# A change to a kernel

A Trainium2 kernel in raw Bass for eight cores. Each change is traced through the code before it is run; then its result is given, and at the end why.

## The inputs

From the reference program:

~~~python
D_MODEL = 2048
BATCH = 1
SEQ = 512
DEPTH = 1
CHUNK = 64
MIX_WIDTH = D_MODEL
HG_HEADS = 8
HG_HEAD_DIM = 128
HG_WIDTH = HG_HEADS * HG_HEAD_DIM
ATT_HEADS = 8
ATT_HEAD_DIM = 128
ATT_WIDTH = ATT_HEADS * ATT_HEAD_DIM
LEFT_CHUNKS = 8
BAND = (LEFT_CHUNKS + 1) * CHUNK
REL_CLIP = 128
D_FF = 5632
CONV_WIDTH = 3
PLE_DIM = 256
EPS = 1e-6
IN_SPLITS = (HG_WIDTH, HG_WIDTH, HG_WIDTH, HG_WIDTH, ATT_WIDTH, ATT_WIDTH, ATT_WIDTH)
IN_COLS = sum(IN_SPLITS)
kernel_name = "hybrid_hgrn2_chunkattn_convffn_ple"
_drawn_inputs = setup_inputs
def setup_inputs(seed: int = 0) -> dict:
    key = jax.random.key(seed)
    ks = jax.random.split(key, 20)
    f32 = jnp.float32
    nrm = lambda k, shape, s: jax.random.normal(k, shape, f32) * s
    return {
        "x": nrm(ks[0], (BATCH, SEQ, D_MODEL), 1.0),
        "p": nrm(ks[1], (DEPTH, BATCH, SEQ, PLE_DIM), 1.0),
        "norm_mix": 1.0 + nrm(ks[2], (DEPTH, D_MODEL), 0.02),
        "w_in": nrm(ks[3], (DEPTH, D_MODEL, IN_COLS), D_MODEL ** -0.5),
        "lb_logits": nrm(ks[4], (DEPTH + 1, HG_WIDTH), 0.5),
        "hg_norm": 1.0 + nrm(ks[5], (DEPTH, HG_HEAD_DIM), 0.02),
        "rel_bias": nrm(ks[6], (DEPTH, ATT_HEADS, 2 * REL_CLIP + 1), 0.5),
        "w_out": nrm(ks[7], (DEPTH, MIX_WIDTH, D_MODEL), MIX_WIDTH ** -0.5),
        "norm_ffn": 1.0 + nrm(ks[8], (DEPTH, D_MODEL), 0.02),
        "w_up": nrm(ks[9], (DEPTH, D_MODEL, 2 * D_FF), D_MODEL ** -0.5),
        "conv_w": nrm(ks[10], (DEPTH, CONV_WIDTH, 2 * D_FF), CONV_WIDTH ** -0.5),
        "conv_b": nrm(ks[11], (DEPTH, 2 * D_FF), 0.02),
        "w_down": nrm(ks[12], (DEPTH, D_FF, D_MODEL), D_FF ** -0.5),
        "norm_ple": 1.0 + nrm(ks[13], (DEPTH, D_MODEL), 0.02),
        "w_ple_gate": nrm(ks[14], (DEPTH, D_MODEL, D_MODEL), D_MODEL ** -0.5),
        "w_ple_proj": nrm(ks[15], (DEPTH, PLE_DIM, D_MODEL), PLE_DIM ** -0.5),
        "final_norm": 1.0 + nrm(ks[16], (D_MODEL,), 0.02),
    }
def setup_inputs(seed=0):
    import zlib
    import numpy as np
    out = dict(_drawn_inputs(seed))
    spreads = {}
    factors = {'norm_mix': 4.549,
     'hg_norm': 5.919,
     'norm_ffn': 12.469,
     'conv_b': 12.382,
     'norm_ple': 200.0,
     'final_norm': 24.528,
     'p': 8.0,
     'w_ple_gate': 8.0,
     'w_ple_proj': 8.0}
    for name, (base, spread) in spreads.items():
        noise = np.random.default_rng([zlib.crc32(name.encode()), seed]).standard_normal(out[name].shape)
        drawn = base * np.exp(spread * noise) if base else spread * noise
        out[name] = __import__('jax').numpy.asarray(drawn.astype(out[name].dtype))
    for name, factor in factors.items():
        out[name] = (out[name] * factor).astype(out[name].dtype)
    return out
~~~

## The kernel

This version passes the check below. Parts that the changes do not touch are left out, as marked.

~~~python
from contextlib import ExitStack
import concourse.bass as bass
from concourse import mybir
F32 = mybir.dt.float32
F32R = mybir.dt.float32r
U32 = mybir.dt.uint32
ALU = mybir.AluOpType
ACT = mybir.ActivationFunctionType
AX = mybir.AxisListType
CORES = 8
P = 128
S = 512
D = 2048
KT = D // P
HEADS = 8
OWN = S // CORES
HALO = 2
T = OWN + HALO
ST = S // P
HIST = S - P
Q0 = P - T
FFT = 5632 // P
PK = 2
EPS = 1e-6
LOWEST = -3.3895314e38
LEVELS = 8
GH = 4
POOL_SQ = list(range(0, KT, 2))
ACT_SQ = list(range(1, KT, 2))
SQ_AFTER = [5, 12]
RING = 4
QUARTERS = 8
MORE = QUARTERS + 1
NEXT = [12, 0, 1, 4, 5, 2, 6, 7, 3, 8, 9, 10, 11]
EARLY = 3
UW = 2048
HW = UW // 2
NSPLIT = 4
AHEAD = NSPLIT - 1
DC = D // S
UC = FFT // 4
OWN_PARTS = [("AQ", 0), ("AQ", 1), ("OG", 0), ("OG", 1), ("RQ", 0), ("RQ", 1)]
OF = []
_own = [(_kind, _c, _k) for _kind, _c in OWN_PARTS for _k in range(8)]
for (_kind, _h), _follow in zip([(_kind, _h) for _kind in "KF" for _h in range(HEADS)],
                                [(0, 0), (0, 4), (4, 0)] + [(2, 2), (3, 2), (2, 3)] * 2 + [(2, 2), (3, 2), (3, 0)] + [(0, 0)] * 4):
    for _k in range(2):
        OF.append((_kind, _h, _k))
        OF += [_own.pop(0) for _ in range(_follow[_k])]
assert not _own
for _kind, _count, _halves in [
        ("V", 4, 8),
        ("O", DC, KT // 2),
        ("U", 2 * UC, KT // 2),
        ("D", DC, FFT // 2),
        ("G", DC, KT // 2)]:
# ... lines 57 to 60 left out
FIRST, LAST = {}, {}
for _n, (_kind, _c, _) in enumerate(OF):
    FIRST.setdefault((_kind, _c), _n)
    LAST[_kind, _c] = _n
HALVES = len(OF)
SHARED = FIRST["E", 0]
MIXER = FIRST["O", 0]
def step_after(n, us):
    left = us
    while left > 0:
        n += 1
        left -= 5.2 if OF[n][0] in "KFV" else 1.4
    return n
OWN_TURNS = [(kind, step_after(LAST[kind, c], 1.0), c) for kind, c in OWN_PARTS]
RQ_AT = OWN_PARTS.index(("RQ", 0))
AQ_T = [at for kind, at, _ in OWN_TURNS if kind == "AQ"]
SC_AT, PT_AT = [], []
for _h in range(HEADS):
    SC_AT.append(max([LAST["K", _h] + 2, AQ_T[_h // GH] + 1] + [x + 2 for x in SC_AT[-1:]]))
    PT_AT.append(max([step_after(SC_AT[-1], 3.5)] + [x + 1 for x in PT_AT[-1:]]))
LEVEL_AT = [LAST["F", 3] + 2, LAST["F", 7] + 2]
HIST_AT = [LEVEL_AT[0] + LEVELS + 1, LEVEL_AT[1] + LEVELS]
LB_AT = LAST["K", 0] + 10
REC_AT = [LAST["V", 0] + 2, LAST["V", 1] + 2]
ATT_AT = [LAST["V", 2] + 2, LAST["V", 3] + 2]
H_SQUARED = [LAST["O", DC - 1] + 4, LAST["D", DC - 1] + 1]
H_TURN = {}
for _r, _kind in enumerate("OD"):
    for _c in range(DC):
        H_TURN[LAST[_kind, _c] + (3 if _c < DC - 1 else 2)] = (_r, _c)
assert LEVEL_AT[0] + LEVELS <= LEVEL_AT[1] and LEVEL_AT[1] + LEVELS <= REC_AT[0]
LOW_DVE = 3 * HW // 4
def level_offset(m):
    return 1024 - 1024 // m
def odd_blocks(ap, m):
    return ap.rearrange("p (b two m) -> p b two m", two=2, m=m)[:, :, 1, :]
def build(nc, xT, x_own, gains, w_all, lb_logits, hg_gain, bias_rows, halo_flag, conv, pT, masks, eye,
          gain_rows, outT):
    with ExitStack() as ctx:
        def sem(name):
            return ctx.enter_context(nc.semaphore(name))
        cursor = [(nc.sbuf_base + 63) // 64 * 64]
        def put(name, shape, dt=F32):
            size = 4
            for d in shape[1:]:
                size *= d
            off = cursor[0]
            cursor[0] += (size + 31) // 32 * 32
            return nc.alloc_sbuf_tensor_at(name, shape, dt, offset=off)
        ring = [put(f"ring{i}", [P, UW]) for i in range(RING)]
        w_hi = [put(f"w_hi{i}", [P, HW], F32R) for i in range(NSPLIT)]
        w_lo = [put(f"w_lo{i}", [P, HW], F32R) for i in range(NSPLIT)]
# ... lines 113 to 116 left out
        ones = put("ones", [P, P])
# ... lines 118 to 132 left out
        rstd = put("rstd", [P, S])
# ... lines 134 to 140 left out
        cursor[0] -= 4 * KT * T
        n_hi = put("n_hi", [P, KT, T], F32R)
        score_at = cursor[0]
        sq = [put(f"sq{i}", [P, S]) for i in range(3)]
        sq_sum = [put(f"sq_sum{i}", [P, S]) for i in range(2)]
        cursor[0] = score_at
        own_tok = [put(f"own_tok{i}", [P, S]) for i in range(2)]
        cursor[0] = score_at
# ... lines 149 to 195 left out
        xs = put("xs", [P, KT, S])
# ... lines 197 to 222 left out
        a_hi = put("a_hi", [P, KT, S], F32R)
        a_lo = put("a_lo", [P, KT, S], F32R)
# ... lines 225 to 230 left out
        assert cursor[0] <= nc.sbuf_usable_end, (cursor[0], nc.sbuf_usable_end)
        bank = [ctx.enter_context(nc.psum_tensor(f"bank{i}", [P, S], F32)) for i in range(8)]
        unit_in = [sem(f"unit_in{i}") for i in range(RING + MORE + EARLY)]
        first_in = [sem(f"first_in{i}") for i in range(4)]
        last_in_half = [sem(f"last_in_half{i}") for i in range(2)]
        x_in = [sem(f"x_in{i}") for i in range(8)]
        gain_in = sem("gain_in")
# ... lines 238 to 240 left out
        consts = sem("consts")
        nh_ready = sem("nh_ready")
        nl_ready = sem("nl_ready")
        sq_ready = [sem("sq_ready_pool"), sem("sq_ready_act")]
        sq_added = [sem("sq_added_pool"), sem("sq_added_dve")]
        ms_done = sem("ms_done")
        root_ready = sem("root_ready")
        rstd_ready = sem("rstd_ready")
        hi_ready = sem("hi_ready")
        lo_ready = sem("lo_ready")
        lo_pool = sem("lo_pool")
        half_done = sem("half_done")
        tile_read = sem("tile_read")
# ... lines 254 to 265 left out
        pt_copied = sem("pt_copied")
# ... lines 267 to 315 left out
        slot_of, load_of, before = [], [], []
# ... lines 317 to 327 left out
            slot_of.append(i)
            last_in[i] = u
        def landed(n):
            if n < 4:
                return first_in[n], 16
            if n >= HALVES - 2:
                return last_in_half[n - HALVES + 2], 16
            return unit_in[slot_of[n // 2]], 16 * (load_of[n // 2] - (slot_of[n // 2] < 2))
        def raw(n):
            at = n % 2 * HW
            return ring[slot_of[n // 2]][:, at:at + HW]
        def row_gain(c):
            return (gain_row, late_row)[c // 2][0:OWN, c % 2 * S:c % 2 * S + S]
        block = ctx.enter_context(nc.Block())
        @block.sync
        def _(sp):
            def load_x(i):
                sp.dma_start(xs[:, 2 * i:2 * i + 2, :], xT[:, 2 * i:2 * i + 2, :]).then_inc(x_in[i], 16)
            def load_half(n):
                sp.dma_start(raw(n), w_all[n // 2][:, n % 2 * HW:n % 2 * HW + HW]).then_inc(landed(n)[0], 16)
            load_x(0)
            load_half(0)
            for i in range(1, 4):
                load_x(i)
            load_half(1)
            for i in range(4, 8):
                load_x(i)
            load_half(2)
            load_half(3)
            for u in range(2, HALVES // 2):
                if before[u] is not None:
                    sp.wait_ge(lo_ready, 2 * before[u] + 2)
                    if 2 * before[u] >= SHARED:
                        sp.wait_ge(lo_pool, 2 * before[u] + 2 - SHARED)
                elif slot_of[u] >= RING + QUARTERS:
                    sp.wait_ge(y_ready, 2)
                elif u >= RING:
                    sp.wait_ge(half_done, FIRST["V", 3] + 2 * ((slot_of[u] - RING) // 2) + 2)
                if u == HALVES // 2 - 1:
                    load_half(2 * u)
                    load_half(2 * u + 1)
                else:
                    sp.dma_start(ring[slot_of[u]][:], w_all[u]).then_inc(unit_in[slot_of[u]], 16)
            for i in range(DC):
                cols = slice(S * i, S * i + S)
                sp.wait_ge(*((res_act, i + 1) if i < 2 else (res_dve, i - 1)))
                sp.dma_start(outT[:, cols], h[0:OWN, cols]).then_inc(stored, 16)
            sp.wait_ge(stored, 16 * DC)
        @block.gpsimd
        def _(pool):
            nc.gpsimd.memset(ones[:], 1.0)
            nc.gpsimd.memset(eps[:], EPS).then_inc(consts, 1)
            nc.gpsimd.memset(sq_sum[0][:], 0.0).then_inc(sq_added[0], 1)
            for i, m in enumerate(POOL_SQ):
                pool.wait_ge(x_in[m // 2], 16)
                pool.wait_ge(sq_added[0], i + 1)
                nc.gpsimd.tensor_tensor(sq[0][:], xs[:, m, :], xs[:, m, :], ALU.mult).then_inc(sq_ready[0], 1)
                pool.wait_ge(sq_ready[0], i + 1)
                nc.gpsimd.tensor_tensor(sq_sum[0][:], sq_sum[0][:], sq[0][:], ALU.add).then_inc(sq_added[0], 1)
            for j in range(2 * UC):
                c, half = divmod(j, 2)
                t0, t1, t2 = (tap[half][i][:] for i in range(3))
                at = 4 * j
                pool.wait_ge(taps_ready, j + 1)
                nc.gpsimd.tensor_tensor(t1, t1, t0, ALU.add)
                nc.gpsimd.tensor_tensor(t2, t2, conv_c[:, at:at + 4, 3:4].to_broadcast([P, 4, OWN]),
                                        ALU.add).then_inc(pool_steps, 1)
                pool.wait_ge(pool_steps, j + 1)
                nc.gpsimd.tensor_tensor(t2, t2, t1, ALU.add).then_inc(conv_ready, 1)
                if half:
                    pool.wait_ge(conv_ready, j + 1)
                    pool.wait_ge(silu_done, c + 1)
                    if c:
                        pool.wait_ge(fl_ready, c)
                    nc.gpsimd.tensor_tensor(f_tmp[:], silu[:], t2, ALU.mult).then_inc(f_ready, 1)
                    pool.wait_ge(fh_ready, c + 1)
                    nc.gpsimd.tensor_tensor(f_both[:, 4 * c:4 * c + 4, OWN:], f_tmp[:],
                                            f_both[:, 4 * c:4 * c + 4, 0:OWN].bitcast(F32), ALU.subtract).then_inc(fl_ready, 1)
            for n in range(SHARED, HALVES + 4):
                if n == FIRST["G", 1]:
                    pool.wait_ge(row_in, 16)
                    pool.wait_ge(half_done, LAST["D", DC - 1] + 1)
                    pool.wait_ge(lo_pool, n - SHARED)
                    nc.gpsimd.tensor_copy(late_row[0:OWN, :], gain_row[OWN:2 * OWN, :]).then_inc(row_moved, 1)
                    pool.wait_ge(row_moved, 1)
                for c in range(DC - 1):
                    if n == LAST["G", c] + 12:
                        cols = slice(S * c, S * c + S)
                        pool.wait_ge(row_in, 16)
                        if c == DC - 2:
                            pool.wait_ge(row_moved, 1)
                        pool.wait_ge(h_ready, 2 * DC + c + 1)
                        nc.gpsimd.tensor_tensor(out_row[c][0:OWN, :], h[0:OWN, cols], row_gain(c),
                                                ALU.mult).then_inc(row_applied, 1)
                if n < HALVES:
                    pool.wait_ge(hi_ready, n + 1)
                    nc.gpsimd.tensor_tensor(w_lo[n % NSPLIT][:, LOW_DVE:], raw(n)[:, LOW_DVE:],
                                            w_hi[n % NSPLIT][:, LOW_DVE:].bitcast(F32), ALU.subtract).then_inc(lo_pool, 1)
        @block.scalar
        def _(act):
            def high(n):
                act.wait_ge(*landed(n))
                if n >= NSPLIT:
                    act.wait_ge(half_done, n - NSPLIT + 1)
                nc.scalar.activation(w_hi[n % NSPLIT][:], raw(n), ACT.Copy).then_inc(hi_ready, 1)
            def square(m):
                i = ACT_SQ.index(m)
                if i >= 2:
                    act.wait_ge(sq_added[1], i)
                nc.scalar.activation(sq[1 + i % 2][:], xs[:, m, :], ACT.Square).then_inc(sq_ready[1], 1)
            def copy_own(i, kind, c):
                act.wait_ge(half_done, LAST[kind, c] + 1)
                if i == 0:
                    act.wait_ge(rstd_ready, 1)
                if i >= 2:
                    act.wait_ge(own_turned, i - 1)
                nc.scalar.activation(own_tok[i % 2][0:T, :], bank[2 + i % 2][0:T, :], ACT.Copy,
                                     scale=tok_rstd[0:T, ST:ST + 1]).then_inc(own_copied, 1)
# ... lines 446 to 456 left out
            def exponent(hd):
                act.wait_ge(sc_max, hd + 1)
                b = hd % 2
                nc.scalar.activation(prob[b][0:T, :], prob[b][0:T, :], ACT.Exp, bias=neg_max[0:T, b:b + 1],
                                     accum_out=row_sum[0:T, b:b + 1]).then_inc(sc_exp, 1)
            def copy_prob(hd):
                act.wait_ge(pt_done, hd + 1)
                nc.scalar.activation(prob_t[:, hd, :, :].rearrange("p j t -> p (j t)"), bank[5][:, 0:ST * T],
                                     ACT.Copy).then_inc(pt_copied, 1)
# ... lines 466 to 484 left out
            def square_o(g):
                act.wait_ge(hg_og, g + 1)
                nc.scalar.activation(o_sq[:, 0:GH * T], bank[6][:, 0:GH * T], ACT.Square).then_inc(hg_sq, 1)
            def root_o(g):
                act.wait_ge(hg_ms, g + 1)
                nc.scalar.activation(o_rs[:, 0:GH * T], bank[7][:, 0:GH * T], ACT.Sqrt, bias=eps[:],
                                     scale=1.0 / P).then_inc(hg_root, 1)
# ... lines 492 to 497 left out
            def y_high(i):
                act.wait_ge(*((y_ready, i + 1) if i < 2 else (y_att, i - 1)))
                nc.scalar.activation(y_hi[:, GH * i:GH * i + GH, :], y[:, GH * i:GH * i + GH, :],
                                     ACT.Copy).then_inc(yh_ready, 1)
            def square_h(r, c, tokens):
                act.wait_ge(h_ready, DC * r + c + 1)
                nc.scalar.activation(h_sq[0:tokens, :], h[0:tokens, S * c:S * c + S], ACT.Square,
                                     accum_out=ssq[0:tokens, r, c:c + 1]).then_inc(h_squared, 1)
            def root_h(r, tokens):
                act.wait_ge(h_summed, r + 1)
                nc.scalar.activation(h_root[0:tokens, r:r + 1], ss[0:tokens, r:r + 1], ACT.Sqrt, bias=eps[0:tokens, :],
                                     scale=1.0 / D).then_inc(root_ready, 1)
            def stream_high(r, c):
                act.wait_ge(nf_ready, DC * r + c + 1)
                tiles = slice(4 * c, 4 * c + 4)
                dst = n_both[:, tiles, 0:OWN] if r else n_hi[:, tiles, :]
                nc.scalar.activation(dst, n_f[:, tiles, 0:OWN if r else T], ACT.Copy).then_inc(n_high, 1)
# ... lines 515 to 522 left out
            def silu_gate(c):
                act.wait_ge(conv_ready, 2 * c + 1)
                if c:
                    act.wait_ge(f_ready, c)
                nc.scalar.activation(silu[:], tap[0][2][:], ACT.Silu).then_inc(silu_done, 1)
            def f_high(c):
                act.wait_ge(f_ready, c + 1)
                nc.scalar.activation(f_both[:, 4 * c:4 * c + 4, 0:OWN], f_tmp[:], ACT.Copy).then_inc(fh_ready, 1)
            def upper_gate(c):
                act.wait_ge(half_done, LAST["G", c] + 1)
                if c >= 2:
                    act.wait_ge(h_ready, 2 * DC + c - 1)
                nc.scalar.activation(g_sig[c % 2][0:OWN, :], bank[4 + c][OWN:2 * OWN, :], ACT.Copy).then_inc(gu_ready, 1)
# ... lines 536 to 547 left out
            act.dma_start(gain[:], gains).then_inc(gain_in, 16)
            act.wait_ge(consts, 1)
            nc.scalar.activation(tok_root[:, 0:1], eps[:], ACT.Copy)
            act.wait_ge(gain_in, 16)
            for m in range(KT):
                if m % 2 == 0:
                    act.wait_ge(x_in[m // 2], 16)
                nc.scalar.activation(a_hi[:, m, :], xs[:, m, :], ACT.Copy,
                                     scale=gain[:, 0, m:m + 1]).then_inc(nh_ready, 1)
                if m == 1:
                    high(0)
                if m == 9:
                    high(1)
                if m in SQ_AFTER:
                    square(ACT_SQ[SQ_AFTER.index(m)])
            high(2)
            for m in ACT_SQ[len(SQ_AFTER):]:
                square(m)
            high(3)
            act.dma_start(ident[:], eye).then_inc(const_in, 16)
            act.dma_start(lbl[:], lb_logits).then_inc(const_in, 16)
            act.dma_start(hgn[:], hg_gain).then_inc(const_in, 16)
            act.dma_start(flag[:], halo_flag).then_inc(const_in, 16)
            act.dma_start(mask[:], masks).then_inc(const_in, 16)
            act.dma_start(p_own[:], pT).then_inc(const_in, 16)
            act.dma_start(bias[0:T], bias_rows).then_inc(const_in, 16)
            act.dma_start(conv_c[:], conv).then_inc(const_in, 16)
            high(4)
            high(5)
            high(6)
            act.wait_ge(ms_done, 1)
            nc.scalar.activation(root[:], bank[7][:], ACT.Sqrt, bias=eps[:], scale=1.0 / D)
# ... lines 580 to 661 left out
        def _(dve):
            steps = [0]
            def step(inst):
                steps[0] += 1
                inst.then_inc(dve_steps, 1)
            def settle():
                dve.wait_ge(dve_steps, steps[0])
            def low(n):
                dve.wait_ge(hi_ready, n + 1)
                cols = slice(0, LOW_DVE if n >= SHARED else HW)
                nc.vector.tensor_tensor(w_lo[n % NSPLIT][:, cols], raw(n)[:, cols], w_hi[n % NSPLIT][:, cols].bitcast(F32),
                                        ALU.subtract).then_inc(lo_ready, 1)
            def window_low(m):
                dve.wait_ge(nh_ready, m + 1)
                nc.vector.scalar_tensor_tensor(a_lo[:, m, :], xs[:, m, :], gain[:, 0, m:m + 1],
                                               a_hi[:, m, :].bitcast(F32), ALU.mult, ALU.subtract).then_inc(nl_ready, 1)
            def lower_bounds():
                dve.wait_ge(const_in, 8 * 16)
# ... lines 680 to 683 left out
                nc.vector.tensor_tensor(lb[:, 1, :], lbl[:, 0, :], lb[:, 0, :], ALU.subtract)
                nc.vector.tensor_tensor(lb[:, 2, :], lbl[:, 1, :], lb[:, 0, :], ALU.subtract).then_inc(lb_step, 1)
                dve.wait_ge(lb_exp, 1)
                step(nc.vector.tensor_tensor(lb[:, 3, :], lb[:, 1, :], lb[:, 2, :], ALU.add))
# ... lines 688 to 694 left out
            def evac_tile(t, dst):
                dve.wait_ge(half_done, (LAST["K", t] if t < HEADS else LAST["F", t - HEADS]) + 1)
                if t > HEADS:
                    dve.wait_ge(f_prep, t - HEADS)
                nc.vector.tensor_tensor(dst[:], bank[t % 2][:], rstd[:], ALU.mult).then_inc(tile_read, 1)
            def keys(hd):
                if hd >= 2:
                    dve.wait_ge(sc_done, hd - 1)
                evac_tile(hd, k_sb[hd % 2])
# ... lines 704 to 718 left out
            def zero_queries():
                nc.vector.memset(intra[0][:], 0.0)
                nc.vector.memset(intra[1][:], 0.0)
                nc.vector.memset(qg[0][:], 0.0)
                nc.vector.memset(qg[1][:], 0.0).then_inc(q_zeroed, 1)
# ... lines 724 to 737 left out
            def halves(buf, m):
                return buf[:, 0:S].rearrange("p (b two m) -> p b two m", two=2, m=m)
# ... lines 740 to 775 left out
            def gate_o(g):
                dve.wait_ge(mix_done, g + 1)
                nc.vector.scalar_tensor_tensor(
                    o_gate[:, 0:GH * T], bank[6][:, 0:GH * T], hgn[:, 0:1],
                    gate[:, GH * g:GH * g + GH, :].rearrange("p h t -> p (h t)"), ALU.mult, ALU.mult).then_inc(hg_og, 1)
# ... lines 781 to 789 left out
            def y_low(i):
                dve.wait_ge(yh_ready, i + 1)
                cols = slice(GH * i, GH * i + GH)
                nc.vector.tensor_tensor(y_lo[:, cols, :], y[:, cols, :], y_hi[:, cols, :].bitcast(F32),
                                        ALU.subtract).then_inc(yl_ready, 1)
# ... lines 795 to 800 left out
            def add_down(c):
                dve.wait_ge(half_done, LAST["D", c] + 1)
                cols = h[0:OWN, S * c:S * c + S]
                step(nc.vector.tensor_tensor(cols, cols, bank[4 + c][0:OWN, :], ALU.add))
                settle()
                nc.vector.tensor_tensor(cols, cols, bank[4 + c][OWN:2 * OWN, :], ALU.add).then_inc(h_ready, 1)
# ... lines 807 to 835 left out
            def stream_low(r, c):
                dve.wait_ge(n_high, DC * r + c + 1)
                tiles = slice(4 * c, 4 * c + 4)
                hi, lo = (n_both[:, tiles, 0:OWN], n_both[:, tiles, OWN:]) if r else (n_hi[:, tiles, :], n_lo[:, tiles, :])
                nc.vector.tensor_tensor(lo, n_f[:, tiles, 0:OWN if r else T], hi.bitcast(F32), ALU.subtract).then_inc(n_ready, 1)
# ... lines 841 to 850 left out
            def sum_gate(c):
                dve.wait_ge(gu_ready, c + 1)
                sig = g_sig[c % 2][0:OWN, :]
                nc.vector.tensor_tensor(sig, sig, bank[4 + c][0:OWN, :], ALU.add).then_inc(gate_summed, 1)
            def apply_gate(c):
                dve.wait_ge(gs_ready, c + 1)
                dve.wait_ge(half_done, LAST["E", c] + 1)
                sig = g_sig[c % 2][0:OWN, :]
                step(nc.vector.tensor_tensor(sig, sig, bank[c][0:OWN, :], ALU.mult))
                settle()
                cols = h[0:OWN, S * c:S * c + S]
                nc.vector.tensor_tensor(cols, cols, sig, ALU.add).then_inc(h_ready, 1)
            nc.vector.memset(sq_sum[1][:], 0.0).then_inc(sq_added[1], 1)
            def add_square(i):
                dve.wait_ge(sq_ready[1], i + 1)
                dve.wait_ge(sq_added[1], i + 1)
                nc.vector.tensor_tensor(sq_sum[1][:], sq_sum[1][:], sq[1 + i % 2][:], ALU.add).then_inc(sq_added[1], 1)
            for m in range(KT):
                window_low(m)
                if m == 1:
                    low(0)
                if m == 9:
                    low(1)
                if m in SQ_AFTER:
                    add_square(SQ_AFTER.index(m))
            low(2)
            for i in range(len(SQ_AFTER), len(ACT_SQ)):
                add_square(i)
            dve.wait_ge(sq_added[0], len(POOL_SQ) + 1)
            dve.wait_ge(sq_added[1], len(ACT_SQ) + 1)
            nc.vector.tensor_tensor(sq_sum[1][:], sq_sum[1][:], sq_sum[0][:], ALU.add).then_inc(sq_added[1], 1)
            low(3)
            low(4)
            low(5)
            low(6)
            dve.wait_ge(root_ready, 1)
            nc.vector.reciprocal(tok_rstd[:, 0:ST], tok_root[:, 0:ST])
            nc.vector.reciprocal(tok_rstd[0:T, ST:ST + 1], tok_root[0:T, ST:ST + 1])
            nc.vector.reciprocal(rstd[:], root[:]).then_inc(rstd_ready, 1)
            dve.wait_ge(rstd_ready, 1)
            for n in range(1, HALVES + 5):
# ... lines 892 to 897 left out
                    if n == LAST["D", c] + 1:
                        add_down(c)
                for hd in range(HEADS):
                    if n == LAST["K", hd] + 1:
                        keys(hd)
                    if n == LAST["F", hd] + 1:
                        evac_tile(HEADS + hd, f_pre)
# ... lines 905 to 961 left out
        def _(pe):
            def parts(n, kk, width):
                cols = slice(kk * width, (kk + 1) * width)
                return w_hi[n % NSPLIT][:, cols], w_lo[n % NSPLIT][:, cols]
            def window_tile(n, kind, i, k):
                t = i + (HEADS if kind == "F" else 0)
                out = bank[t % 2][:]
                if k == 0 and t >= 2:
                    pe.wait_ge(tile_read, t - 1)
                for kk in range(8):
                    kt = 8 * k + kk
                    if n < 2:
                        pe.wait_ge(nl_ready, kt + 1)
                    hi, lo = parts(n, kk, P)
                    nc.tensor.matmul(out, hi, a_hi[:, kt, :], start=kt == 0, stop=False)
                    nc.tensor.matmul(out, hi, a_lo[:, kt, :], start=False, stop=False)
                    mm = nc.tensor.matmul(out, lo, a_hi[:, kt, :], start=False, stop=kt == KT - 1)
                return mm
            def window_values(n, c, k):
                for kk in range(2):
                    kt = 2 * k + kk
                    hi, lo = parts(n, kk, S)
                    for j in range(ST):
                        if kt == 0 and c == 0:
                            if j < 2:
                                pe.wait_ge(tile_read, 2 * HEADS - 1 + j)
                            else:
                                pe.wait_ge(own_copied, len(OWN_PARTS) - 3 + j)
                        if kt == 0 and c:
                            pe.wait_ge(iv_act if j % 2 == 0 else iv_dve, 2 * (c - 1) + j // 2 + 1)
                        x_hi, x_lo = a_hi[:, kt, j * P:(j + 1) * P], a_lo[:, kt, j * P:(j + 1) * P]
                        nc.tensor.matmul(bank[j][:], x_hi, hi, start=kt == 0, stop=False)
                        nc.tensor.matmul(bank[j][:], x_lo, hi, start=False, stop=False)
                        mm = nc.tensor.matmul(bank[j][:], x_hi, lo, start=False, stop=kt == KT - 1)
                        if kt == KT - 1 and j < ST - 1:
                            mm.then_inc(iv_done, 1)
                return mm
            def own_columns(n, k, out, x_hi, x_lo, t0, t1, tiles, ready=None):
                for kk in range(2):
                    kt = 2 * k + kk
                    if ready is not None:
                        pe.wait_ge(ready[0], ready[1] + kt // 4 + 1)
                    hi, lo = parts(n, kk, S)
                    nc.tensor.matmul(out, x_hi[:, kt, t0:t1], hi, start=kt == 0, stop=False)
                    nc.tensor.matmul(out, x_lo[:, kt, t0:t1], hi, start=False, stop=False)
                    mm = nc.tensor.matmul(out, x_hi[:, kt, t0:t1], lo, start=False, stop=kt == tiles - 1)
                return mm
# ... lines 1009 to 1020 left out
            def half_unit(n):
                kind, i, k = OF[n]
                pe.wait_ge(lo_ready, n + 1)
                if n >= SHARED:
                    pe.wait_ge(lo_pool, n - SHARED + 1)
                if kind in "KF":
                    mm = window_tile(n, kind, i, k)
                elif kind == "V":
                    mm = window_values(n, i, k)
                elif kind in ("AQ", "RQ", "OG"):
                    s = OWN_PARTS.index((kind, i))
                    if k == 0 and s >= 2:
                        pe.wait_ge(own_copied, s - 1)
                    mm = own_columns(n, k, bank[2 + s % 2][0:T, :], a_hi, a_lo, S - T, S, KT)
                elif kind == "O":
                    if k == 0:
                        pe.wait_ge(iv_dve if i % 2 else iv_act, 6 + i // 2 + 1)
                    mm = own_columns(n, k, bank[i][0:T, :], y_hi, y_lo, 0, T, KT, (yl_ready, 0) if i == 0 else None)
                elif kind == "U":
                    if k == 0:
                        pe.wait_ge(*((u_copied, i - 1) if i >= 2 else (h_ready, i + 1)))
                    mm = own_columns(n, k, bank[i % 2][0:T, :], n_hi, n_lo, 0, T, KT, (n_ready, 0) if i == 0 else None)
                elif kind == "D":
                    mm = paired_columns(n, k, bank[4 + i], f_both, FFT, (fl_ready, 0) if i == 0 else None)
                elif kind == "E":
                    if i == 0:
                        pe.wait_ge(pl_ready, 1)
                    pe.wait_ge(*((u_copied, 2 * UC - 1 + i) if i < 2 else (taps_ready, 2 * UC - 3 + i)))
                    mm = own_columns(n, k, bank[i][0:OWN, :], p_hi, p_lo, 0, OWN, PK)
                else:
                    if i < DC - 1:
                        mm = paired_columns(n, k, bank[4 + i], n_both, KT, (n_ready, DC) if i == 0 else None)
                    else:
                        mm = own_columns(n, k, bank[4 + i][0:OWN, :], n_both[:, :, 0:OWN], n_both[:, :, OWN:], 0, OWN, KT)
                mm.then_inc(half_done, 1)
            def window_norm():
                pe.wait_ge(sq_added[1], len(ACT_SQ) + 2)
                nc.tensor.matmul(bank[7][:], ones[:], sq_sum[1][:], start=True, stop=True)
                for j in range(ST + 1):
                    cols = slice(j * P, (j + 1) * P) if j < ST else slice(S - T, S)
                    mm = nc.tensor.matmul(bank[6][0:cols.stop - cols.start, 2 * j:2 * j + 2], sq_sum[1][:, cols],
                                          ones[:, 0:2], start=True, stop=True)
                mm.then_inc(ms_done, 1)
            def turn_own(i):
                pe.wait_ge(own_copied, i + 1)
                if i >= 2:
                    pe.wait_ge(own_ready, i - 1)
                for c in range(GH):
                    mm = nc.tensor.transpose(bank[6 + i % 2][:, c * T:(c + 1) * T], own_tok[i % 2][0:T, c * P:(c + 1) * P],
                                             ident[0:T, 0:T])
                mm.then_inc(own_turned, 1)
            def scores(hd):
                pe.wait_ge(tile_read, hd + 1)
                pe.wait_ge(own_ready, hd // GH + 1)
                if hd:
                    pe.wait_ge(sc_read, hd)
                nc.tensor.matmul(bank[4][0:T, :], aq[:, hd, :], k_sb[hd % 2][:], start=True, stop=True).then_inc(sc_done, 1)
            def transpose_prob(hd):
                pe.wait_ge(sc_prob, hd + 1)
                if hd:
                    pe.wait_ge(pt_copied, hd)
                for j in range(ST):
                    mm = nc.tensor.transpose(bank[5][:, j * T:(j + 1) * T], prob[hd % 2][0:T, j * P:(j + 1) * P],
                                             ident[0:T, 0:T])
                mm.then_inc(pt_done, 1)
# ... lines 1086 to 1118 left out
            def values_ready(c):
                pe.wait_ge(iv_act, 2 * c + 2)
                pe.wait_ge(iv_dve, 2 * c + 2)
# ... lines 1122 to 1133 left out
            def sum_o(g):
                pe.wait_ge(hg_sq, g + 1)
                if g:
                    pe.wait_ge(hg_root, g)
                nc.tensor.matmul(bank[7][:, 0:GH * T], ones[:], o_sq[:, 0:GH * T], start=True, stop=True).then_inc(hg_ms, 1)
# ... lines 1139 to 1147 left out
            def turn_h(r, c):
                tokens = (T, OWN)[r]
                pe.wait_ge(h_ready, DC * r + c + 1)
                if r == 0 and c == 0:
                    pe.wait_ge(y_att, 2)
                for k in range(4):
                    kt = 4 * c + k
                    mm = nc.tensor.transpose(bank[4 + c][:, k * tokens:(k + 1) * tokens],
                                             h[0:tokens, kt * P:(kt + 1) * P], ident[0:tokens, 0:tokens])
                mm.then_inc(h_turned, 1)
            def sort_tokens():
                pe.wait_ge(h_squared, DC)
                pe.wait_ge(order_ready, 1)
                nc.tensor.matmul(bank[4][0:T, S - DC:S], halo_first[0:T, :], ssq[0:T, 0, :], start=True,
                                 stop=True).then_inc(h_sorted, 1)
            def turn_u(j):
                pe.wait_ge(u_copied, j + 1)
                pe.wait_ge(*((taps_ready, j - 1) if j >= 2 else (h_ready, 2 + j + 1)))
                for k in range(4):
                    mm = nc.tensor.transpose(bank[2 + j % 2][:, k * T:(k + 1) * T], u_tok[j % 2][0:T, k * P:(k + 1) * P],
                                             ident[0:T, 0:T])
                mm.then_inc(u_turned, 1)
            for n in range(HALVES):
                half_unit(n)
                if n in H_TURN:
                    turn_h(*H_TURN[n])
                if n == H_SQUARED[0]:
                    sort_tokens()
                if n == 2:
                    window_norm()
                for i, (_, at, _) in enumerate(OWN_TURNS):
                    if n == at:
# ... lines 1180 to 1199 left out
def kernel(x, p, norm_mix, w_in, lb_logits, hg_norm, rel_bias, w_out, norm_ffn,
# ... lines 1201 to 1209 left out
    WIDTH = HEADS * P
    def tiles(part, hd):
        at = part * WIDTH + hd * P
        return w_in[0][:, at:at + P].reshape(KT, P, P).transpose(1, 0, 2).reshape(P, 2, HW).transpose(1, 0, 2)
    def chunk(w, c):
        return w[:, S * c:S * c + S].reshape(-1, 2, P, S).transpose(0, 2, 1, 3).reshape(-1, P, HW)
    PARTS = {"RQ": 0, "F": 1, "I": 2, "OG": 3, "AQ": 4, "K": 5, "AV": 6}
# ... lines 1217 to 1254 left out
    for core in range(CORES):
# ... lines 1256 to 1272 left out
    args = [nc.dram_tensor(n, maps[0][n].shape, mybir.dt.from_np(maps[0][n].dtype), kind="ExternalInput").ap()
            for n in names]
    out = nc.dram_tensor("out_t", (OWN, D), F32, kind="ExternalOutput").ap()
# ... lines 1276 to 1279 left out
~~~

## The check

Each version is built for the chip and then run in the instruction-level simulator with its race detector on. The run must end, and the outputs must be finite and agree with the reference within bounds. A version can fail by a data race, a semaphore race, a deadlock, NaN or inf, wrong values, a read of memory that it has not written, or a refusal by the build. The simulator fills memory that was never written with NaN and refuses most reads of bytes that still belong to an earlier tile. The race detector takes semaphore waits and drains, with what follows from them, as order. Queue order serves between TensorE's matmuls and transposes, except in the row-tile case below; on another engine it does not order a compute instruction's write after an earlier compute instruction's read, whatever the distance. It also counts as data races, when nothing orders them, two engines on one PSUM bank and 32-partition quadrant, reads included; two matmuls from different row tiles of one tiling mode into one bank and quadrant; and two Pool instructions in which different Q7 cores both read or both write the same 16 partitions, the cores being counted from each operand's start partition. A wait on an engine's compute instruction covers its earlier compute instructions. Most reads of SBUF or PSUM bytes last written under another tensor's name are refused, padding included.

## Change 1, to the kernel above

~~~diff
--- before.py
+++ after.py
@@ -25,9 +25,8 @@
 LOWEST = -3.3895314e38
 LEVELS = 8
 GH = 4
-POOL_SQ = list(range(0, KT, 2))
-ACT_SQ = list(range(1, KT, 2))
-SQ_AFTER = [5, 12]
+SQUARES = 6
+EARLY_SQ = {4: 0, 6: 1, 8: 2, 10: 3, 12: 4}
 RING = 4
 QUARTERS = 8
 MORE = QUARTERS + 1
@@ -42,8 +41,9 @@
 OWN_PARTS = [("AQ", 0), ("AQ", 1), ("OG", 0), ("OG", 1), ("RQ", 0), ("RQ", 1)]
 OF = []
 _own = [(_kind, _c, _k) for _kind, _c in OWN_PARTS for _k in range(8)]
-for (_kind, _h), _follow in zip([(_kind, _h) for _kind in "KF" for _h in range(HEADS)],
-                                [(0, 0), (0, 4), (4, 0)] + [(2, 2), (3, 2), (2, 3)] * 2 + [(2, 2), (3, 2), (3, 0)] + [(0, 0)] * 4):
+OF += [("K", _h, _k) for _k in range(2) for _h in range(2)]
+for (_kind, _h), _follow in zip([(_kind, _h) for _kind in "KF" for _h in range(HEADS)][2:],
+                                [(0, 4)] + [(3, 3)] * 2 + [(2, 3), (2, 2), (3, 2), (2, 3), (2, 2), (3, 2), (4, 0)] + [(0, 0)] * 4):
     for _k in range(2):
         OF.append((_kind, _h, _k))
         OF += [_own.pop(0) for _ in range(_follow[_k])]
@@ -141,8 +141,8 @@
         cursor[0] -= 4 * KT * T
         n_hi = put("n_hi", [P, KT, T], F32R)
         score_at = cursor[0]
-        sq = [put(f"sq{i}", [P, S]) for i in range(3)]
-        sq_sum = [put(f"sq_sum{i}", [P, S]) for i in range(2)]
+        sq = [put(f"sq{i}", [P, S]) for i in range(SQUARES)]
+        sq_sum = put("sq_sum", [P, S])
         cursor[0] = score_at
         own_tok = [put(f"own_tok{i}", [P, S]) for i in range(2)]
         cursor[0] = score_at
@@ -231,7 +231,10 @@
         assert cursor[0] <= nc.sbuf_usable_end, (cursor[0], nc.sbuf_usable_end)
         bank = [ctx.enter_context(nc.psum_tensor(f"bank{i}", [P, S], F32)) for i in range(8)]
         unit_in = [sem(f"unit_in{i}") for i in range(RING + MORE + EARLY)]
-        first_in = [sem(f"first_in{i}") for i in range(4)]
+        piece_in = [sem(f"piece_in{i}") for i in range(4)]
+        first_in = [sem(f"first_in{i}") for i in range(2)]
+        piece_hi = sem("piece_hi")
+        piece_lo = sem("piece_lo")
         last_in_half = [sem(f"last_in_half{i}") for i in range(2)]
         x_in = [sem(f"x_in{i}") for i in range(8)]
         gain_in = sem("gain_in")
@@ -241,8 +244,8 @@
         consts = sem("consts")
         nh_ready = sem("nh_ready")
         nl_ready = sem("nl_ready")
-        sq_ready = [sem("sq_ready_pool"), sem("sq_ready_act")]
-        sq_added = [sem("sq_added_pool"), sem("sq_added_dve")]
+        sq_ready = sem("sq_ready")
+        sq_added = sem("sq_added")
         ms_done = sem("ms_done")
         root_ready = sem("root_ready")
         rstd_ready = sem("rstd_ready")
@@ -328,14 +331,16 @@
             slot_of.append(i)
             last_in[i] = u
         def landed(n):
-            if n < 4:
-                return first_in[n], 16
+            if 2 <= n < 4:
+                return first_in[n - 2], 16
             if n >= HALVES - 2:
                 return last_in_half[n - HALVES + 2], 16
             return unit_in[slot_of[n // 2]], 16 * (load_of[n // 2] - (slot_of[n // 2] < 2))
         def raw(n):
             at = n % 2 * HW
             return ring[slot_of[n // 2]][:, at:at + HW]
+        def tile_bank(t):
+            return bank[4 + t if t < 2 else t % 2]
         def row_gain(c):
             return (gain_row, late_row)[c // 2][0:OWN, c % 2 * S:c % 2 * S + S]
         block = ctx.enter_context(nc.Block())
@@ -345,15 +350,19 @@
                 sp.dma_start(xs[:, 2 * i:2 * i + 2, :], xT[:, 2 * i:2 * i + 2, :]).then_inc(x_in[i], 16)
             def load_half(n):
                 sp.dma_start(raw(n), w_all[n // 2][:, n % 2 * HW:n % 2 * HW + HW]).then_inc(landed(n)[0], 16)
-            load_x(0)
-            load_half(0)
-            for i in range(1, 4):
-                load_x(i)
-            load_half(1)
+            def load_piece(i, part):
+                cols = slice(i * HW + part * HW // 2, i * HW + (part + 1) * HW // 2)
+                sp.dma_start(ring[0][:, cols], w_all[0][:, cols]).then_inc(piece_in[2 * part + i], 16)
+            for part in range(2):
+                load_x(part)
+                load_piece(0, part)
+                load_piece(1, part)
+            load_x(2)
+            load_x(3)
+            load_half(2)
+            load_half(3)
             for i in range(4, 8):
                 load_x(i)
-            load_half(2)
-            load_half(3)
             for u in range(2, HALVES // 2):
                 if before[u] is not None:
                     sp.wait_ge(lo_ready, 2 * before[u] + 2)
@@ -377,13 +386,6 @@
         def _(pool):
             nc.gpsimd.memset(ones[:], 1.0)
             nc.gpsimd.memset(eps[:], EPS).then_inc(consts, 1)
-            nc.gpsimd.memset(sq_sum[0][:], 0.0).then_inc(sq_added[0], 1)
-            for i, m in enumerate(POOL_SQ):
-                pool.wait_ge(x_in[m // 2], 16)
-                pool.wait_ge(sq_added[0], i + 1)
-                nc.gpsimd.tensor_tensor(sq[0][:], xs[:, m, :], xs[:, m, :], ALU.mult).then_inc(sq_ready[0], 1)
-                pool.wait_ge(sq_ready[0], i + 1)
-                nc.gpsimd.tensor_tensor(sq_sum[0][:], sq_sum[0][:], sq[0][:], ALU.add).then_inc(sq_added[0], 1)
             for j in range(2 * UC):
                 c, half = divmod(j, 2)
                 t0, t1, t2 = (tap[half][i][:] for i in range(3))
@@ -430,11 +432,14 @@
                 if n >= NSPLIT:
                     act.wait_ge(half_done, n - NSPLIT + 1)
                 nc.scalar.activation(w_hi[n % NSPLIT][:], raw(n), ACT.Copy).then_inc(hi_ready, 1)
+            def high_piece(i, part):
+                cols = slice(part * HW // 2, (part + 1) * HW // 2)
+                act.wait_ge(piece_in[2 * part + i], 16)
+                nc.scalar.activation(w_hi[i][:, cols], raw(i)[:, cols], ACT.Copy).then_inc((piece_hi, hi_ready)[part], 1)
             def square(m):
-                i = ACT_SQ.index(m)
-                if i >= 2:
-                    act.wait_ge(sq_added[1], i)
-                nc.scalar.activation(sq[1 + i % 2][:], xs[:, m, :], ACT.Square).then_inc(sq_ready[1], 1)
+                if m >= SQUARES:
+                    act.wait_ge(sq_added, m - SQUARES)
+                nc.scalar.activation(sq[m % SQUARES][:], xs[:, m, :], ACT.Square).then_inc(sq_ready, 1)
             def copy_own(i, kind, c):
                 act.wait_ge(half_done, LAST[kind, c] + 1)
                 if i == 0:
@@ -554,16 +559,25 @@
                     act.wait_ge(x_in[m // 2], 16)
                 nc.scalar.activation(a_hi[:, m, :], xs[:, m, :], ACT.Copy,
                                      scale=gain[:, 0, m:m + 1]).then_inc(nh_ready, 1)
-                if m == 1:
-                    high(0)
-                if m == 9:
-                    high(1)
-                if m in SQ_AFTER:
-                    square(ACT_SQ[SQ_AFTER.index(m)])
-            high(2)
-            for m in ACT_SQ[len(SQ_AFTER):]:
+                if m == 0:
+                    high_piece(0, 0)
+                    high_piece(1, 0)
+                if m == 3:
+                    high_piece(0, 1)
+                    high_piece(1, 1)
+                if m == 7:
+                    high(2)
+                    high(3)
+                if m in EARLY_SQ:
+                    square(EARLY_SQ[m])
+            for m in range(len(EARLY_SQ), 8):
                 square(m)
-            high(3)
+            high(4)
+            for m in range(8, 12):
+                square(m)
+            high(5)
+            for m in range(12, KT):
+                square(m)
             act.dma_start(ident[:], eye).then_inc(const_in, 16)
             act.dma_start(lbl[:], lb_logits).then_inc(const_in, 16)
             act.dma_start(hgn[:], hg_gain).then_inc(const_in, 16)
@@ -572,8 +586,6 @@
             act.dma_start(p_own[:], pT).then_inc(const_in, 16)
             act.dma_start(bias[0:T], bias_rows).then_inc(const_in, 16)
             act.dma_start(conv_c[:], conv).then_inc(const_in, 16)
-            high(4)
-            high(5)
             high(6)
             act.wait_ge(ms_done, 1)
             nc.scalar.activation(root[:], bank[7][:], ACT.Sqrt, bias=eps[:], scale=1.0 / D)
@@ -671,6 +683,11 @@
                 cols = slice(0, LOW_DVE if n >= SHARED else HW)
                 nc.vector.tensor_tensor(w_lo[n % NSPLIT][:, cols], raw(n)[:, cols], w_hi[n % NSPLIT][:, cols].bitcast(F32),
                                         ALU.subtract).then_inc(lo_ready, 1)
+            def low_piece(i, part):
+                cols = slice(part * HW // 2, (part + 1) * HW // 2)
+                dve.wait_ge(*((piece_hi, i + 1) if part == 0 else (hi_ready, i + 1)))
+                nc.vector.tensor_tensor(w_lo[i][:, cols], raw(i)[:, cols], w_hi[i][:, cols].bitcast(F32),
+                                        ALU.subtract).then_inc((piece_lo, lo_ready)[part], 1)
             def window_low(m):
                 dve.wait_ge(nh_ready, m + 1)
                 nc.vector.scalar_tensor_tensor(a_lo[:, m, :], xs[:, m, :], gain[:, 0, m:m + 1],
@@ -696,7 +713,7 @@
                 dve.wait_ge(half_done, (LAST["K", t] if t < HEADS else LAST["F", t - HEADS]) + 1)
                 if t > HEADS:
                     dve.wait_ge(f_prep, t - HEADS)
-                nc.vector.tensor_tensor(dst[:], bank[t % 2][:], rstd[:], ALU.mult).then_inc(tile_read, 1)
+                nc.vector.tensor_tensor(dst[:], tile_bank(t)[:], rstd[:], ALU.mult).then_inc(tile_read, 1)
             def keys(hd):
                 if hd >= 2:
                     dve.wait_ge(sc_done, hd - 1)
@@ -860,28 +877,31 @@
                 settle()
                 cols = h[0:OWN, S * c:S * c + S]
                 nc.vector.tensor_tensor(cols, cols, sig, ALU.add).then_inc(h_ready, 1)
-            nc.vector.memset(sq_sum[1][:], 0.0).then_inc(sq_added[1], 1)
-            def add_square(i):
-                dve.wait_ge(sq_ready[1], i + 1)
-                dve.wait_ge(sq_added[1], i + 1)
-                nc.vector.tensor_tensor(sq_sum[1][:], sq_sum[1][:], sq[1 + i % 2][:], ALU.add).then_inc(sq_added[1], 1)
+            def add_square(m):
+                dve.wait_ge(sq_ready, m + 1)
+                if m > 1:
+                    dve.wait_ge(sq_added, m - 1)
+                nc.vector.tensor_tensor(sq_sum[:], sq[0][:] if m == 1 else sq_sum[:], sq[m % SQUARES][:],
+                                        ALU.add).then_inc(sq_added, 1)
             for m in range(KT):
                 window_low(m)
-                if m == 1:
-                    low(0)
-                if m == 9:
-                    low(1)
-                if m in SQ_AFTER:
-                    add_square(SQ_AFTER.index(m))
-            low(2)
-            for i in range(len(SQ_AFTER), len(ACT_SQ)):
-                add_square(i)
-            dve.wait_ge(sq_added[0], len(POOL_SQ) + 1)
-            dve.wait_ge(sq_added[1], len(ACT_SQ) + 1)
-            nc.vector.tensor_tensor(sq_sum[1][:], sq_sum[1][:], sq_sum[0][:], ALU.add).then_inc(sq_added[1], 1)
-            low(3)
+                if m == 0:
+                    low_piece(0, 0)
+                    low_piece(1, 0)
+                if m == 3:
+                    low_piece(0, 1)
+                    low_piece(1, 1)
+                if m == 7:
+                    low(2)
+                    low(3)
+            for m in range(1, 8):
+                add_square(m)
             low(4)
+            for m in range(8, 12):
+                add_square(m)
             low(5)
+            for m in range(12, KT):
+                add_square(m)
             low(6)
             dve.wait_ge(root_ready, 1)
             nc.vector.reciprocal(tok_rstd[:, 0:ST], tok_root[:, 0:ST])
@@ -965,18 +985,30 @@
                 return w_hi[n % NSPLIT][:, cols], w_lo[n % NSPLIT][:, cols]
             def window_tile(n, kind, i, k):
                 t = i + (HEADS if kind == "F" else 0)
-                out = bank[t % 2][:]
-                if k == 0 and t >= 2:
+                out = tile_bank(t)[:]
+                if k == 0 and t >= 4:
                     pe.wait_ge(tile_read, t - 1)
                 for kk in range(8):
                     kt = 8 * k + kk
-                    if n < 2:
-                        pe.wait_ge(nl_ready, kt + 1)
                     hi, lo = parts(n, kk, P)
                     nc.tensor.matmul(out, hi, a_hi[:, kt, :], start=kt == 0, stop=False)
                     nc.tensor.matmul(out, hi, a_lo[:, kt, :], start=False, stop=False)
                     mm = nc.tensor.matmul(out, lo, a_hi[:, kt, :], start=False, stop=kt == KT - 1)
                 return mm
+            def first_tiles(k):
+                for kk in range(8):
+                    kt = 8 * k + kk
+                    pe.wait_ge(nl_ready, kt + 1)
+                    for i in range(2):
+                        n = 2 * k + i
+                        pe.wait_ge(*((piece_lo, i + 1) if kt < 4 else (lo_ready, n + 1)))
+                        out = tile_bank(i)[:]
+                        hi, lo = parts(n, kk, P)
+                        nc.tensor.matmul(out, hi, a_hi[:, kt, :], start=kt == 0, stop=False)
+                        nc.tensor.matmul(out, hi, a_lo[:, kt, :], start=False, stop=False)
+                        mm = nc.tensor.matmul(out, lo, a_hi[:, kt, :], start=False, stop=kt == KT - 1)
+                        if kk == 7:
+                            mm.then_inc(half_done, 1)
             def window_values(n, c, k):
                 for kk in range(2):
                     kt = 2 * k + kk
@@ -1054,11 +1086,12 @@
                         mm = own_columns(n, k, bank[4 + i][0:OWN, :], n_both[:, :, 0:OWN], n_both[:, :, OWN:], 0, OWN, KT)
                 mm.then_inc(half_done, 1)
             def window_norm():
-                pe.wait_ge(sq_added[1], len(ACT_SQ) + 2)
-                nc.tensor.matmul(bank[7][:], ones[:], sq_sum[1][:], start=True, stop=True)
+                pe.wait_ge(sq_added, KT - 1)
+                pe.wait_ge(consts, 1)
+                nc.tensor.matmul(bank[7][:], ones[:], sq_sum[:], start=True, stop=True)
                 for j in range(ST + 1):
                     cols = slice(j * P, (j + 1) * P) if j < ST else slice(S - T, S)
-                    mm = nc.tensor.matmul(bank[6][0:cols.stop - cols.start, 2 * j:2 * j + 2], sq_sum[1][:, cols],
+                    mm = nc.tensor.matmul(bank[6][0:cols.stop - cols.start, 2 * j:2 * j + 2], sq_sum[:, cols],
                                           ones[:, 0:2], start=True, stop=True)
                 mm.then_inc(ms_done, 1)
             def turn_own(i):
@@ -1077,8 +1110,7 @@
                 nc.tensor.matmul(bank[4][0:T, :], aq[:, hd, :], k_sb[hd % 2][:], start=True, stop=True).then_inc(sc_done, 1)
             def transpose_prob(hd):
                 pe.wait_ge(sc_prob, hd + 1)
-                if hd:
-                    pe.wait_ge(pt_copied, hd)
+                pe.wait_ge(*((pt_copied, hd) if hd else (tile_read, 2)))
                 for j in range(ST):
                     mm = nc.tensor.transpose(bank[5][:, j * T:(j + 1) * T], prob[hd % 2][0:T, j * P:(j + 1) * P],
                                              ident[0:T, 0:T])
@@ -1167,13 +1199,15 @@
                     mm = nc.tensor.transpose(bank[2 + j % 2][:, k * T:(k + 1) * T], u_tok[j % 2][0:T, k * P:(k + 1) * P],
                                              ident[0:T, 0:T])
                 mm.then_inc(u_turned, 1)
-            for n in range(HALVES):
+            first_tiles(0)
+            first_tiles(1)
+            for n in range(4, HALVES):
                 half_unit(n)
                 if n in H_TURN:
                     turn_h(*H_TURN[n])
                 if n == H_SQUARED[0]:
                     sort_tokens()
-                if n == 2:
+                if n == 4:
                     window_norm()
                 for i, (_, at, _) in enumerate(OWN_TURNS):
                     if n == at:
~~~

### Trace

1. Hunks in order.
- Constants: `POOL_SQ`, `ACT_SQ` and `SQ_AFTER` give way to `SQUARES = 6` and `EARLY_SQ`.
- `OF`: K0 and K1 are interleaved as halves 0 to 3, with a new follow list.
- SBUF: six `sq` buffers and one `sq_sum` at `score_at`.
- Semaphores: four `piece_in`, two `first_in`, `piece_hi`, `piece_lo`, and a single `sq_ready` and `sq_added`.
- `landed` and `tile_bank`: tiles 0 and 1 move to banks 4 and 5.
- SP: a new order of loads, with unit 0 in four pieces.
- Pool: the memset of the sum and the square loop go.
- ACT: `high_piece`, a new `square`, a new prologue order.
- DVE: `low_piece`, `tile_bank` in `evac_tile`, a new `add_square`, a new prologue order.
- PE: `first_tiles`, the wait in `window_tile`, `window_norm` at n == 4, `transpose_prob` on `tile_read`.

2. `OF`. The heads after `[2:]` number 14. The follow list has 1 + 2 + 7 + 4 = 14 entries. Its counts add to 4 + 12 + 32 + 0 = 48, which empties `_own`, so the assert holds. Halves: 0 = (K,0,0), 1 = (K,1,0), 2 = (K,0,1), 3 = (K,1,1), 4 = (K,2,0). `LAST["K",0]` is 2 and `LAST["K",1]` is 3. The total before V stays 80. The host packing of `w_all` is in `kernel`, partly left out, so its agreement with `OF` is not visible.

3. Pieces. `load_piece(i, part)` fills `ring[0]` columns i·1024 + part·512 onward, 512 wide, with `piece_in[2 * part + i]`, one DMA per semaphore. `high_piece` waits for the same index at 16. Part 0 increments `piece_hi` to 1, 2, and part 1 increments `hi_ready` to 1, 2; `high(2)` and `high(3)` make it 3, 4. `low_piece` waits for those counts and yields `piece_lo` 1, 2 and `lo_ready` 1, 2. Does `first_tiles` read too early? For kt 0 to 3 it reads columns below 512 after `piece_lo` i + 1; for kt 4 to 7 it waits `lo_ready` n + 1 with n = 0, 1; for kt 8 to 15, n = 2, 3. The wait `nl_ready` kt + 1 covers `a_hi` and `a_lo`. These close. `slot_of[0]` being 0 lies in left-out lines.

4. `half_done` in `first_tiles` counts 1, 2 at kt 7 and 3, 4 at kt 15. `high(4)` waits for 1, `high(5)` for 2, `high(6)` for 3. The PE reaches 1 from `nl_ready` 8 and `lo_ready` 1, both issued by DVE before any wait on `hi_ready` 5. No cycle appears there.

5. Banks. Tile 2 uses bank 0 and tile 3 bank 1, fresh, hence no wait for t < 4. Tile 4 takes bank 0 after `tile_read` 3, which is the evacuation of tile 2. Tiles 0 and 1 sit in banks 4 and 5. `scores(0)` writes bank 4 after `tile_read` 1, and `transpose_prob(0)` writes bank 5 after `tile_read` 2. The wait `tile_read` 2 is met by `keys(1)`, at DVE's n = 4, which has no `sc_done` wait. The PSUM collision rule by bank and quadrant in the Trainium skill's PSUM page is respected here.

6. The removed Pool block carried the order of `ones` towards the PE. `window_norm` now has `pe.wait_ge(consts, 1)`; the increment sits on the memset of `eps`, and a wait covers the earlier memset of `ones`. Closed. `sq_sum` is no longer zeroed, but `add_square(1)` computes `sq[0] + sq[1]`, writing every byte first. Closed.

7. Counts of the squares. `add_square(m)` runs for m = 1 to 15, each increment one, so `sq_added` equals m once add m is done. Add 1 waits `sq_ready` 2; add 2 waits `sq_ready` 3 and `sq_added` 1; add 15 waits `sq_ready` 16 and `sq_added` 14. `window_norm` waits for `KT - 1` = 15. These agree.

8. Reuse of `sq`. `square(m)` writes `sq[m % 6]`, and for m >= 6 first does `act.wait_ge(sq_added, m - SQUARES)`. Is that count the one that frees the buffer?
- m = 15: writes `sq[3]`, last holding square 9, read by add 9, which makes the count 9. The wait is for 9. Good.
- m = 10: writes `sq[4]`, read by add 4. The wait is for 4. Good.
- m = 7: writes `sq[1]`, read by add 1. The wait is for 1. Good.
- m = 6: writes `sq[0]`. Square 0 has no add of its own; it is read by add 1, in `sq[0][:] if m == 1 else sq_sum[:]`, which makes the count 1. The wait is for 0, which is true from the start.

So `square(6)` does not wait for the read of `sq[0]`.

9. Does anything else order ACT's `square(6)` after DVE's `add_square(1)`? ACT waits before it: `consts` (Pool), `gain_in`, `x_in`, `piece_in`, and `first_in` for `high(2)` and `high(3)`; with n < NSPLIT those have no `half_done` wait. SP issues all those DMAs without any wait. `high(4)`, the first ACT wait on the PE, comes after squares 5, 6 and 7. No path leads from DVE to ACT there. The left-out ACT lines just before the prologue precede `add_square(1)` in any case: `add_square(1)` needs `sq_ready` 2, and DVE issues it after `window_low(15)`, which needs `nh_ready` 16, the sixteenth copy of ACT's own loop. So any DVE signal for that read could only be seen by ACT after its loop, and between loop and `square(6)` stand only `square(5)` and the zero wait.

10. Is the overlap real or only formal? After `nh_ready` 16, ACT runs `square(5)`, one [128, 512] activation, then `square(6)` into `sq[0]`. DVE meanwhile runs `window_low(15)`, also 512 fp32 elements with two tensor inputs, then add 1. By the formulas of the Trainium skill's ScalarE page an immediate ACTIVATE of 512 takes about 186 + 427 ns, while a two-input fp32 DVE op of 512 takes about 691 ns by its VectorE page. So the write begins around or before the read of `sq[0]`. In either timing the pair is unordered, and the engines have independent streams.

11. Remaining places. `sq` and `sq_sum` take 7 × 2048 = 14336 bytes from `score_at`, against 10240 before; the final cursor follows later overlays, and lines 149 to 195 are left out, so which tensor lies under the extra 4096 bytes is not settled. The operands are legal: no Pool access to PSUM, and F32 to F32R splits keep their form.

12. Weighing. Splits, banks and matmul counts close. The fault is the wait of zero in `square(6)`: ACT writes `sq[0]` while DVE's `add_square(1)` has its read of `sq[0]` unordered against it. It is met in the prologue on every schedule, since no semaphore path exists. Wrong sums could follow from it, but the detector should report the unordered accesses first. The forecast is a data race on `sq[0]`.

Verdict before the run: it fails with a data race (chance of passing: 4 in 100).

### Result

The version failed with a data race.

~~~text
RaceCondition: Single-core race (core 0)
WRITE(sq0_86) without proper synchronization with prior op WRITE(sq0_86) which is Activation instruction #12, but this WRITE is only synchronized with Activation instructions through #0.
Prior Instruction I-1081 : ACT Activation out=[dt.float32@sq0_86_set:[[512, 128], [1, 512]]] in=[dt.float32@xs_131_set:[[8192, 128], [1, 512]], 0, 1, 0] func=ActivationFunctionType.Square  update:S[sq_ready]++1
Current Instruction I-1108 : ACT Activation wait:S[sq_added]>=0 out=[dt.float32@sq0_86_set:[[512, 128], [1, 512]]] in=[dt.float32@xs_131_set+3072:[[8192, 128], [1, 512]], 0, 1, 0] func=ActivationFunctionType.Square  update:S[sq_ready]++1
~~~

## Trying a fix

Step 8 found this. I-1108 reads `xs` at offset 3072 = 6 × 512, so it is `square(6)`, waiting `sq_added` >= 0. I-1081 is `square(0)`, the prior write of `sq[0]`; the missing wait on add 1 leaves that write unordered too.

~~~diff
--- before.py
+++ after.py
@@ -439,5 +439,5 @@
             def square(m):
                 if m >= SQUARES:
-                    act.wait_ge(sq_added, m - SQUARES)
+                    act.wait_ge(sq_added, max(1, m - SQUARES))
                 nc.scalar.activation(sq[m % SQUARES][:], xs[:, m, :], ACT.Square).then_inc(sq_ready, 1)
             def copy_own(i, kind, c):
~~~

Count 1 means add 1 has read `sq[0]`, and add 1 follows `sq_ready` 2, so both the earlier write and the read are ordered. Squares 7 to 15 keep their waits. Add 1 needs only squares 0 and 1, sixteen copies and halves 2 and 3, all before `square(6)` on ACT, so no cycle arises. The left-out overlays over the extra 4096 bytes and the host packing remain the risk; a pass is likely. Chance of passing: 84 in 100.

The patched version deadlocked.

~~~text
DeadlockException: Deadlock detected!
simulate(): machine quiescent with 47 timeline(s) still parked — deadlock:
  core 0 I-1168: parked on SemWait { wait: SyncWait { sync_type: semaphore, id: 149, ant_name: Some("half_done"), wait_mode: sem_ge_imm, wait_value: Some(10), wait_reg: None }, receive_overhead_ns: 8 }
  core 0 I-1170: parked on DeviceAcquire { device: Engine { engine: Activation, component: WAIT_STAGE }, role: OTHER, parts: DeviceParts { mask: 65535, mode: 0 } }
  core 0 I-186: parked on SemWait { wait: SyncWait { sync_type: semaphore, id: 147, ant_name: Some("lo_ready"), wait_mode: sem_ge_imm, wait_value: Some(10), wait_reg: None }, receive_overhead_ns: 0 }
  core 0 I-2907: parked on SemWait { wait: SyncWait { sync_type: semaphore, id: 157, ant_name: Some("sc_done"), wait_mode: sem_ge_imm, wait_value: Some(1), wait_reg: None }, receive_overhead_ns: 11 }
[cut]
~~~

### A second try, on top of the first

The race on `sq[0]` is gone; a deadlock it hid now shows. The message, cut after four entries, parks I-2907 on `sc_done` >= 1, the count `keys(2)` asks. `keys(2)` runs on DVE at n = `LAST["K",2]` + 1 = 6. `scores(0)` needs `own_ready` 1, hence all of AQ0; the new follow list puts AQ0 in halves 6 to 9, 11 to 13 and 15, so its turn is 16 and `SC_AT[0]` 17. DVE stops first, likely with `lo_ready` at 9, leaving I-186 short of 10 and the PE short of I-1168's `half_done` 10. Formerly AQ0 ended at 12, K2 at 13, `SC_AT[0]` was 14. The list entry `(0, 4)` set it off. `k_sb` has two buffers, so the wait must stay; AQ0 must precede K2's second half.

~~~diff
--- before.py
+++ after.py
@@ -44,5 +44,5 @@
 OF += [("K", _h, _k) for _k in range(2) for _h in range(2)]
 for (_kind, _h), _follow in zip([(_kind, _h) for _kind in "KF" for _h in range(HEADS)][2:],
-                                [(0, 4)] + [(3, 3)] * 2 + [(2, 3), (2, 2), (3, 2), (2, 3), (2, 2), (3, 2), (4, 0)] + [(0, 0)] * 4):
+                                [(8, 0)] + [(2, 2), (3, 2), (2, 3)] * 2 + [(2, 2), (3, 2), (3, 0)] + [(0, 0)] * 4):
     for _k in range(2):
         OF.append((_kind, _h, _k))
~~~

AQ0 takes halves 5 to 12 and K2 ends at 13. The list has 14 entries adding to 48, and from half 13 on `OF` equals the order of the passing version, so its turns and scores keep their places. K0 and K1 stay interleaved. `LB_AT` is 12 instead of 11, a small shift. The host packing and the left-out overlays of the six squares remain unseen; otherwise the counts close. Chance of passing: 86 in 100.

The patched version passed the check.

The pass confirms that both faults are gone for the check; it was not run on a chip. It does not prove the new follow list alone. The patch cures the deadlock and keeps K0 and K1 interleaved, but gives up the change's order of own halves: from half 13 on the earlier order returns. "AQ0 must precede K2's second half" is too strong: calling `keys(2)` and `keys(3)` later on DVE would serve too. That I-2907 is `keys(2)` was inferred, as part of the DVE loop is left out. In the first forecast, "Add 1 needs only squares 0 and 1, sixteen copies and halves 2 and 3" omits halves 0 and 1, whose `low_piece` calls come before it on DVE.

## Why change 1 failed

For the race, the check's rule decides: waits and drains count as order. It says that off TensorE queue order does not order a write after an earlier read, and the first message shows the same for one engine's two writes. Before the change the memset of the sum gave the first count, so `act.wait_ge(sq_added[1], i)` at i = 2 waited for add 0, which had read the same buffer. The patched wait restores that order and cures the fault for the check.

For the deadlock, each engine takes its waits in program order, so a wait must be satisfiable without anything that the same engine does after it. `keys(2)` reuses the buffer that `scores(0)` reads, and the PE reaches those scores only through later `low` calls of DVE. Before the change AQ0 was complete ahead of K2's second half, so the scores came in time; the second patch restores this.

On a chip. This kernel was not run on a chip.

The trace in hindsight. The forecast of the first fault was right. Step 8 decided it: `square(6)` waits for 0 and so for nothing. Steps 9, 10 and 12 set it against DVE's read of `sq[0]` in `add_square(1)`; the pair reported is ACT's own earlier write by `square(0)`, which the trace did not mention. That read is unordered by the same zero wait, though the message does not report it, and the patched version's wait of 1 orders it too.

Step 4 is false in "The PE reaches 1 from `nl_ready` 8 and `lo_ready` 1": at kt 4 tile 1 already waits `lo_ready` 2 ahead of the increment at kt 7, so 2 is needed; its finding of no cycle stands for the waits it names.

Step 9 is false in "SP issues all those DMAs": ACT itself issues the load of `gain`. No DVE signal comes in by it, so the step's conclusion holds.

The trace passed over `keys(2)`. Step 2 counted the follow list and step 5 followed `keys(1)`, but neither compared the end of K2 with the end of AQ0. The run of the first try showed the deadlock behind the race.

Steps 2, 3, 9 and 11 named left-out lines. The pass gives no sign of trouble from the host packing or the six squares' overlays in the patched version.

To carry over, for the check. When a buffer ring's first two items are merged into one consumer step, recompute the reuse wait for the first reused buffer: a threshold that comes to 0 orders neither the earlier read nor the same engine's earlier write. When the order of work changes as well, check each reuse wait for what must run before it: an in-order engine must not wait for something that needs its own later instructions.
